# A change to a kernel

A Trainium2 kernel in raw Bass. Each change is traced through the code before it is run; then its result is given, and at the end why.

## The inputs

From the reference program:

~~~python
D_MODEL = 1024
BATCH = 1
SEQ = 128
DEPTH = 1
DEC_BATCH = 1
DEC_SEQ = 512
PAST_LEN = 128
GRID_W = 64
CONV_WIDTH = D_MODEL // 2
DN_HEADS = 4
DN_DK = (D_MODEL // 2) // DN_HEADS
DN_DV = (D_MODEL // 2) // DN_HEADS
DN_KEY = DN_HEADS * DN_DK
DN_VAL = DN_HEADS * DN_DV
CHUNK = 64
D_FF = 2816
N_MOD = 9
EPS = 1e-6
PROJ_DIM = 3 * CONV_WIDTH + 2 * DN_KEY + 2 * DN_VAL + 4 * DN_HEADS
SPLITS = [CONV_WIDTH, 2 * CONV_WIDTH, 3 * CONV_WIDTH,
          3 * CONV_WIDTH + 2 * DN_KEY + DN_VAL,
          3 * CONV_WIDTH + 2 * DN_KEY + 2 * DN_VAL]
kernel_name = "hybrid_conv_gdn_macaron_diffusion_step"
_drawn_inputs = setup_inputs
def setup_inputs(seed: int = 0) -> dict:
    key = jax.random.key(seed)
    ks = jax.random.split(key, 24)
    nrm = lambda k, shape, s: jax.random.normal(k, shape, jnp.float32) * s
    gain = lambda k, shape: 1.0 + 0.02 * jax.random.normal(k, shape, jnp.float32)
    dt = jnp.exp(jax.random.uniform(ks[15], (DEPTH, 2, DN_HEADS), jnp.float32,
                                    np.log(1e-3), np.log(1e-1)))
    return {
        "x_prompt": nrm(ks[0], (BATCH, SEQ, D_MODEL), 1.0),
        "x_sample": nrm(ks[1], (DEC_BATCH, DEC_SEQ, D_MODEL), 1.0),
        "state_dn_fwd": nrm(ks[2], (DEC_BATCH, DEPTH, DN_HEADS, DN_DK, DN_DV), 1.0),
        "state_dn_bwd": nrm(ks[3], (DEC_BATCH, DEPTH, DN_HEADS, DN_DK, DN_DV), 1.0),
        "c": nrm(ks[4], (DEC_BATCH, D_MODEL), 1.0),
        "c_ctx": nrm(ks[5], (D_MODEL,), 1.0),
        "w_ada": nrm(ks[6], (DEPTH, D_MODEL, N_MOD * D_MODEL), 0.5 * D_MODEL ** -0.5),
        "b_ada": nrm(ks[7], (DEPTH, N_MOD * D_MODEL), 0.02),
        "norm_ffn1": gain(ks[8], (DEPTH, D_MODEL)),
        "w_ffn1_in": nrm(ks[9], (DEPTH, D_MODEL, 2 * D_FF), D_MODEL ** -0.5),
        "w_ffn1_out": nrm(ks[10], (DEPTH, D_FF, D_MODEL), D_FF ** -0.5),
        "norm_mix": gain(ks[11], (DEPTH, D_MODEL)),
        "w_mix_in": nrm(ks[12], (DEPTH, D_MODEL, PROJ_DIM), D_MODEL ** -0.5),
        "conv_w": nrm(ks[13], (DEPTH, 3, CONV_WIDTH), 3 ** -0.5),
        "dn_conv_w": nrm(ks[14], (DEPTH, 3, 2 * DN_KEY + DN_VAL), 3 ** -0.5),
        "dn_a_log": jnp.log(jax.random.uniform(ks[16], (DEPTH, 2, DN_HEADS), jnp.float32, 1.0, 16.0)),
        "dn_dt_bias": dt + jnp.log(-jnp.expm1(-dt)),
        "dn_norm": gain(ks[17], (DEPTH, DN_DV)),
        "w_mix_out": nrm(ks[18], (DEPTH, CONV_WIDTH + DN_VAL, D_MODEL), (CONV_WIDTH + DN_VAL) ** -0.5),
        "norm_ffn2": gain(ks[19], (DEPTH, D_MODEL)),
        "w_ffn2_in": nrm(ks[20], (DEPTH, D_MODEL, 2 * D_FF), D_MODEL ** -0.5),
        "w_ffn2_out": nrm(ks[21], (DEPTH, D_FF, D_MODEL), D_FF ** -0.5),
        "norm_final": gain(ks[22], (D_MODEL,)),
    }
def setup_inputs(seed=0):
    import zlib
    import numpy as np
    out = dict(_drawn_inputs(seed))
    spreads = {}
    factors = {'state_dn_bwd': 2.887,
     'norm_ffn1': 8.0,
     'dn_norm': 64.0,
     'norm_ffn2': 21.738,
     'norm_final': 7.935}
    for name, (base, spread) in spreads.items():
        noise = np.random.default_rng([zlib.crc32(name.encode()), seed]).standard_normal(out[name].shape)
        drawn = base * np.exp(spread * noise) if base else spread * noise
        out[name] = __import__('jax').numpy.asarray(drawn.astype(out[name].dtype))
    for name, factor in factors.items():
        out[name] = (out[name] * factor).astype(out[name].dtype)
    return out
~~~

## The kernel

This version passes the check below. Parts that the changes do not touch are left out, as marked.

~~~python
from contextlib import ExitStack
import numpy as np
import concourse.bass as bass
from concourse import mybir
F32 = mybir.dt.float32
F32R = mybir.dt.float32r
BF16 = mybir.dt.bfloat16
ALU = mybir.AluOpType
ACT = mybir.ActivationFunctionType
P = 128
D = 1024
KD = D // P
TP, TS = 128, 512
T = TP + TS
TH = T // 2
NC = T // P
# ... lines 17 to 19 left out
HEADS = 4
CW = D // 2
# ... lines 22 to 25 left out
BS = 16
LEV0 = 4
LEVELS = 3
BPC = P // BS
GROUPS_DN = 2 * NC
HPL = BPC * (BS * P + BS)
PREP0 = 15
# ... lines 33 to 37 left out
U_MI = U_F1O + 3 * KD
U_MO = U_MI + 28
U_F2I = U_MO + KD
# ... lines 41 to 50 left out
C_ID, C_TRI, C_LEV, C_BLK = 0, P, 3 * P, 3 * P + 2 * LEVELS * P
C_NEG = C_BLK + P
C_SUB = C_NEG + 2 * P
NCONST = C_SUB + BS * BS
def constants():
# ... lines 56 to 58 left out
    for d in range(2):
        a, b = (j, i) if d == 0 else (i, j)
        out[:, C_TRI + d * P:C_TRI + (d + 1) * P] = a <= b
        for m in range(LEVELS):
            s = LEV0 + m
            joined = (a >> s) + 1 == (b >> s)
            c = C_LEV + (d * LEVELS + m) * P
            out[:, c:c + P] = -1.0 * (joined & ((b >> s) % 2 == 1))
        out[:, C_NEG + d * P:C_NEG + (d + 1) * P] = np.where(a <= b, 0.0, NEG)
    out[:, C_BLK:C_BLK + P] = j // BS == i // BS
    out[:, C_SUB:] = (np.eye(BS) - np.triu(np.ones((BS, BS)), 1)).reshape(1, -1)
    return out
def hybrid_layer(nc, x_prompt, x_sample, state_f, state_b, c, c_ctx, w_ada, b_ada, norm1, w1i, w1o, norm_mix,
                 w_mi, conv_w, dn_conv_w, a_log, dt_bias, dn_norm, w_mo, norm2, w2i, w2o, norm_f, consts,
                 y_prompt, y_sample, s_out_f, s_out_b):
    ctx = ExitStack()
    with ctx:
        sem = lambda name: ctx.enter_context(nc.semaphore(name))
        place = {"at": 16512}
        def sb(name, shape, dt, at=None):
            size = int(np.prod(shape[1:])) * (2 if dt == BF16 else 4)
            if at is None:
                at = place["at"]
                place["at"] += (size + 31) // 32 * 32
            return nc.alloc_sbuf_tensor_at(name, shape, dt, offset=at)
        x = sb("x", [P, KD, T], F32)
        at_h = place["at"]
        h_hi = sb("h_hi", [P, KD, T + 2], F32R)
        h_lo = sb("h_lo", [P, KD, T + 2], F32R)
        at_g = place["at"]
# ... lines 89 to 103 left out
        ident = sb("ident", [P, P], F32)
# ... lines 105 to 111 left out
        xin = sb("xin", [P, NC, D], F32, at=at_g)
        vrow = sb("vrow", [NROWS, P], F32, at=at_g + 20 * KB)
        brow = sb("brow", [9 * KD, P], F32, at=at_g + 20 * KB + 512)
        at_ada = at_g + (KF + 8) * 4 * T
# ... lines 116 to 119 left out
        assert at_ada + ADA * 8 * KB + 2048 + 1024 <= at_g + 2 * KF * 4 * T
        B = 4 * T
        qkv = sb("qkv", [P, 12, T], F32, at=at_g)
        zs = sb("zs", [P, 4, T], F32, at=at_g + 12 * B)
        yc = sb("yc", [P, 4, T], F32, at=at_g + 16 * B)
        ot = sb("ot", [P, HEADS, T], F32, at=at_g + 20 * B)
        wab = sb("wab", [P, KD, NAB], F32, at=at_g + 20 * B)
        wab_2 = sb("wab_2", [P, KD, 2, NAB], F32R, at=at_g + 20 * B + 512)
        abt = sb("abt", [2 * NAB, T + 2], F32, at=at_g + 20 * B + 1536)
        negf = sb("negf", [P, 2, P], F32, at=at_g + 22 * B)
        ktok = sb("ktok", [P, NC, CW], F32, at=at_g + 24 * B)
        vtok = sb("vtok", [P, NC, CW], F32, at=at_g + 28 * B)
        ss = sb("ss", [P, 4, T], F32, at=at_g + 36 * B)
        cc = sb("cc", [P, T], F32, at=at_g + 40 * B)
        uu = sb("uu", [P, T], F32, at=at_g + 41 * B)
        cv = sb("cv", [P, T], F32, at=at_g + 42 * B)
# ... lines 136 to 144 stand in the diff
            gsm[name] = sb("s_" + name, [P, 2, NC, HEADS], F32, at=off)
            off += 160
        off = at_g + 22 * B + 1024
        for name, width in (("ab", NC * NAB), ("adt", 16)):
            gsm[name] = sb(name, [P, width], F32, at=off)
            off += 4 * width
        spots = [at_g + 24 * B + 2048 * i for i in range(10)]
        per = lambda name: [sb(f"{name}{d}", [P, HEADS, P], F32, at=spots.pop(0)) for d in range(2)]
        DT = per("DT")
        gtri = DT
        Erow, LTp, QKp, qgp = per("Erow"), per("LTp"), per("QKp"), per("qgp")
        spots = [at_g + 20 * B + 2048 * i for i in range(2)]
# ... lines 157 to 163 stand in the diff
        kg, VN, VD, Sa, Sb, Sc = (per(n) for n in ("kg", "VN", "VD", "Sa", "Sb", "Sc"))
        keep = lambda name, n: nc.dram_tensor(name, [NC, 2, n], F32).ap()
        d_lt = keep("d_lt", HEADS * HPL)
        d_qk, d_qg, d_ke = keep("d_qk", P * CW), keep("d_qg", P * CW), keep("d_ke", P * CW)
        d_rt = nc.dram_tensor("d_rt", [NC, 2, 2, P * HEADS * BS], F32).ap()
# ... lines 169 to 175 stand in the diff
        yo_lo = sb("yo_lo", [P, 4, T], F32R, at=at_g + 28 * B)
        xg = sb("xg", [P, 2, T], F32, at=at_h + 2 * B)
        rfin = sb("rfin", [P, NC], F32, at=at_h + 5 * B)
        yo = sb("yo", [P, NC, D], F32, at=at_h + 8 * B)
        ps = [ctx.enter_context(nc.psum_tensor(f"ps{i}", [P, 512], F32)) for i in range(8)]
        acc = [[ps[2 * s][:, 0:TH], ps[2 * s + 1][:, 0:TH]] for s in (0, 1, 3)]
# ... lines 182 to 186 left out
        in_x, in_vec, in_wab, in_adt, in_tri, in_lev = (sem(n) for n in (
            "in_x", "in_vec", "in_wab", "in_adt", "in_tri", "in_lev"))
# ... lines 189 to 210 left out
        cv_rdy, qs_rdy, q2_rdy, ssm, ss_rdy, st_rdy, qn_rdy = (sem(n) for n in (
            "cv_rdy", "qs_rdy", "q2_rdy", "ssm", "ss_rdy", "st_rdy", "qn_rdy"))
        cc_rdy, u_rdy, uc_rdy, y_rdy, z_rdy = (sem(n) for n in ("cc_rdy", "u_rdy", "uc_rdy", "y_rdy", "z_rdy"))
        wab_h, wab_rdy, ab_mm, ab_ev, ab_tr, ab_rdy = (sem(n) for n in (
            "wab_h", "wab_rdy", "ab_mm", "ab_ev", "ab_tr", "ab_rdy"))
        tok_tr, tok_evA, tok_evB = sem("tok_tr"), sem("tok_evA"), sem("tok_evB")
        act_g, dve_g, gsum, gates = sem("act_g"), sem("dve_g"), sem("gsum"), sem("gates")
        pair = lambda n: [sem(f"{n}{d}") for d in range(2)]
        gtri_rdy, row_rdy, erow_rdy, rowm, kk_rdy, dt_rdy, lt_rdy, qk_rdy = (pair(n) for n in (
            "gtri_rdy", "row_rdy", "erow_rdy", "rowm", "kk_rdy", "dt_rdy", "lt_rdy", "qk_rdy"))
        nt_rdy, x_mm, xm_rdy, tr_mm, t_rdy, rr_rdy = (pair(n) for n in (
            "nt_rdy", "x_mm", "xm_rdy", "tr_mm", "t_rdy", "rr_rdy"))
        in_rt = [pair("in_rt_even"), pair("in_rt_odd")]
        st_lt, st_qk, st_rt, in_lt, in_qk = (pair(n) for n in (
            "st_lt", "st_qk", "st_rt", "in_lt", "in_qk"))
# ... lines 226 to 244 left out
        def _(sp):
# ... lines 246 to 288 left out
            def prep_store(g):
                n, d = divmod(g, 2)
                sp.wait_ge(lt_rdy[d], n + 1)
                sp.dma_start(view(d_lt[n, d], [[P, P], [HPL, HEADS], [1, P]]), LTp[d][:, :, :]).then_inc(st_lt[d], 16)
                sp.wait_ge(qk_rdy[d], n + 1)
                sp.dma_start(view(d_qk[n, d], [[CW, P], [1, CW]]), QKp[d][:, :, :]).then_inc(st_qk[d], 16)
                if n > 0:
                    sp.wait_ge(qg_rdy[d], n)
                    sp.dma_start(view(d_qg[n, d], [[CW, P], [1, CW]]), qgp[d][:, :, :]).then_inc(st_qk[d], 16)
                    sp.dma_start(view(d_ke[n, d], [[CW, P], [1, CW]]), kep[d][:, :, :]).then_inc(st_qk[d], 16)
            def batch(b):
                return [(n, d, 64 * d + 32 * (n % 2)) for n in range(2 * b, min(2 * b + 2, NC)) for d in range(2)]
            def pack(b):
                if b > 0:
                    sp.wait_ge(solved, b)
                for n, d, p0 in batch(b):
                    sp.wait_ge(st_lt[d], 16 * (n + 1))
                    sp.dma_start(sub["u"][p0:p0 + 32, :, :], view(d_lt[n, d], [[BS * P + BS, 32], [P, BS], [1, BS]])
                                 ).then_inc(pk_in, 16)
            def unpack(b):
                sp.wait_ge(solved, b + 1)
                for n, d, p0 in batch(b):
                    for kind in range(2):
                        src = sub["x" if kind == d else "xt"]
                        sp.dma_start(view(d_rt[n, d, kind], [[BS * BS, 32], [1, BS * BS]]), src[p0:p0 + 32, :, :]
                                     ).then_inc(st_rt[d], 16)
            for n in range(28):
                col = strip_col(n)
                load_w(U_MI + n, n % 2, w_mi_v[:, :, col:col + P], KD)
                if n == 1:
                    sp.wait_ge(mm_done, U_MI)
                    sp.dma_start(wab[:, :, :], w_mi_v[:, :, AB0:AB0 + NAB]).then_inc(in_wab, 16)
                    sp.dma_start(tri[:, :, :], consts[:, C_TRI:C_TRI + 2 * P].rearrange("p (a b) -> p a b", a=2)
                                 ).then_inc(in_tri, 16)
                    sp.dma_start(negf[:, :, :], consts[:, C_NEG:C_NEG + 2 * P].rearrange("p (a b) -> p a b", a=2)
                                 ).then_inc(in_tri, 16)
                    sp.dma_start(sub["mask"][:, :, :], consts[:, C_SUB:C_SUB + BS * BS].rearrange(
                        "p (a b) -> p a b", a=BS)).then_inc(in_tri, 16)
# ... lines 327 to 330 left out
                g = n - PREP0 - 4
                if g >= 0:
                    prep_store(g)
                if g == 3:
                    pack(0)
                if g == 6:
# ... lines 337 to 363 stand in the diff
                        sp.wait_ge(w_mm[d], n - 1)
                    sp.wait_ge(st_lt[d], 16 * (n + 1))
                    sp.dma_start(LT[d][:, :, :], view(d_lt[n, d], [[P, P], [HPL, HEADS], [1, P]])
                                 ).then_inc(in_lt[d], 16)
                    if n > 0:
                        sp.wait_ge(st_qk[d], 16 * (3 * n + 1))
                        sp.dma_start(ke[d][:, :, :], view(d_ke[n, d], [[CW, P], [1, CW]])).then_inc(in_lt[d], 16)
            def dn_load_o(n):
                for d in range(2):
                    if n > 0:
                        sp.wait_ge(o_mm[d], n)
                    sp.wait_ge(st_qk[d], 16 * (3 * n + 1))
                    sp.dma_start(QK[d][:, :, :], view(d_qk[n, d], [[CW, P], [1, CW]])).then_inc(in_qk[d], 16)
                    if n > 0:
# ... lines 378 to 383 stand in the diff
            for n in range(1, NC):
                dn_load_t(n)
                if n == NC - 2:
                    unpack(2)
                dn_load_o(n)
            for j in range(2, KD):
                load_w(U_MO + j, j % 2, w_mo_v[:, :, P * j:P * j + P], KD)
# ... lines 391 to 401 left out
        def _(pe):
# ... lines 403 to 425 left out
            def spread(m):
                pe.wait_ge(r_rdy, 2 * m + 1)
                for t in range(NC):
                    last = pe.matmul(ps[4 + t // 4][:, t % 4 * P:t % 4 * P + P], rms[:, t:t + 1].to_broadcast([P, P]),
                                     ident[:, :], start=True, stop=True)
                last.then_inc(sum_mm, 1)
            pe.wait_ge(in_vec, 11 * 16)
            pe.transpose(ps[0][:, 0:NROWS], vrow[:, :], ident[0:NROWS, 0:NROWS])
            pe.transpose(ps[0][:, P:P + 9 * KD], brow[:, :], ident[0:9 * KD, 0:9 * KD]).then_inc(vec_tr, 1)
            pe.wait_ge(in_x, 16 * NC)
            for n in range(10):
                if n >= 2:
                    pe.wait_ge((x_evA, x_evB)[n % 2], n // 2)
                for m in range(4):
                    k, t = divmod(4 * n + m, NC)
                    last = pe.transpose(ps[2 + n % 2][:, m * P:m * P + P], xin[:, t, k * P:k * P + P], ident[:, :])
# ... lines 442 to 448 left out
            def ada_turn(n, blocks):
# ... lines 450 to 452 left out
                for b in range(blocks):
                    last = pe.transpose(adat[:, b * P:b * P + P], ada_r[:, b * P:b * P + P], ident[:, :])
# ... lines 455 to 518 left out
            def row(n, d):
                pe.wait_ge(gtri_rdy[d], n + 1)
                if n > 0:
                    pe.wait_ge(dt_rdy[d], n)
# ... lines 523 to 528 left out
            def products(n, d):
                t = chunk(n, d) * P
                if n == 0 and d == 0:
                    pe.wait_ge(qn_rdy, 4)
                else:
                    pe.wait_ge(lt_rdy[1 - d], n + d)
                    pe.wait_ge(qk_rdy[1 - d], n + d)
                for h in range(HEADS):
                    kt = qkv[:, 4 + h, t:t + P]
                    pe.matmul(hs(ps[6], h), kt, kt, start=True, stop=True)
                    last = pe.matmul(hs(ps[7], h), kt, qkv[:, h, t:t + P], start=True, stop=True)
# ... lines 540 to 546 left out
            for n in range(2, 28):
# ... lines 548 to 568 left out
                if n == 12:
                    pe.wait_ge(ab_ev, 1)
                    for t in range(NC):
                        for i in range(2):
                            last = pe.matmul(ps[6][:, t * NAB:(t + 1) * NAB], abt[:, t * P:t * P + P],
                                             ident[0:2 * NAB, i * NAB:(i + 1) * NAB], start=i == 0, stop=i == 1)
# ... lines 575 to 579 left out
                        gv = gsm["g"][:, d].rearrange("p c h -> p (c h)")
                        pe.matmul(ps[7][:, 32 * d:32 * d + 20], tri[:, d, :], gv, start=True, stop=True)
                        last = pe.matmul(ps[7][:, 64 + 32 * d:64 + 32 * d + 20], ones_t, gv, start=True, stop=True)
                    last.then_inc(gsum, 1)
                g = n - PREP0 - 1
                if 0 <= g < GROUPS_DN:
                    mask_row(*divmod(g, 2))
# ... lines 587 to 607 stand in the diff
                pe.wait_ge(t_rdy[d], 3 * n + m + 1)
                if n > 0 or m > 0:
                    pe.wait_ge(xm_rdy[d], 3 * n + m)
                nt = (NTa, NTb)[(3 * n + m) % 2][d]
                for h in range(HEADS):
                    last = pe.matmul(hs(bank[d][3], h), nt[:, h, :], Tm[d][:, h, :], start=True, stop=True)
                last.then_inc(x_mm[d], 1)
            def level_tr(n, d, m):
# ... lines 616 to 620 left out
                for h in range(HEADS):
                    if m < LEVELS - 1:
# ... lines 623 to 633 left out
            def v_product(n, d):
# ... lines 635 to 637 left out
                for h in range(HEADS):
                    rhs = VD[d][:, h, :] if n > 0 else hs(vtok[:, chunk(n, d), :], h)
# ... lines 640 to 664 left out
            def o_spread(i):
# ... lines 666 to 669 left out
                elif i == 2:
                    pe.wait_ge(o_read[1], NC)
                elif i > 2:
                    pe.wait_ge(on_rdy, i - 2)
                for h in range(HEADS):
                    last = pe.matmul(hs(ps[4 + i % 3], h), rc[:, HEADS * i + h:HEADS * i + h + 1].to_broadcast([P, P]),
                                     ident[:, :], start=True, stop=True)
# ... lines 677 to 682 stand in the diff
                if n == NC - 1:
                    for i in range(EARLY):
                        o_squares(i)
                if n < NC - 1:
                    for d in range(2):
                        level_x(n + 1, d, 0)
                if n >= 0:
                    for d in range(2):
                        if n < NC - 1:
                            s_product(n, d)
                        o_product(n, d, s_of(n, d))
                if n < NC - 1:
                    for m in range(LEVELS):
# ... lines 696 to 701 stand in the diff
                            for d in range(2):
                                w_product(n + 1, d, s_of(n + 1, d))
            def pair_tile(k, wait=None):
                if wait is not None:
                    pe.wait_ge(yl_rdy, wait)
                hi, lo = (yc_hi, yc_lo) if k < 4 else (yo_hi, yo_lo)
# ... lines 708 to 715 left out
            def mix_out(j):
                s = j % 2
                pe.wait_ge(lo_ready, U_MO + j + 1)
# ... lines 719 to 726 left out
            pe.wait_ge(lo_ready, U_MO + 2)
# ... lines 728 to 754 left out
            def turn_y(j):
# ... lines 756 to 758 left out
                for t in range(NC):
                    last = pe.transpose(ps[6 + t // 4][:, t % 4 * P:t % 4 * P + P], xg[:, j % 2, t * P:t * P + P],
                                        ident[:, :])
# ... lines 762 to 769 left out
        def _(act):
            def split_hi(u, slot, kt, u_half, first=False):
                act.wait_ge(w_in[slot], 16 * u_half + 16)
                if not first:
                    act.wait_ge(mm_done, u - 1)
                nc.scalar.activation(w_hi[:, slot, 0:kt * P], w_raw[:, slot, 0:kt * P], ACT.Copy
                                     ).then_inc(hi_ready, 1)
# ... lines 777 to 786 left out
            act.dma_start(ident[:, :], consts[:, C_ID:C_ID + P]).then_inc(in_vec, 16)
            act.wait_ge(vec_tr, 1)
            nc.scalar.activation(vec[:, :], ps[0][:, 0:NROWS], ACT.Copy).then_inc(vec_rdy, 1)
            nc.scalar.activation(bada[:, :], ps[0][:, P:P + 9 * KD], ACT.Copy).then_inc(vec_rdy, 1)
# ... lines 791 to 795 left out
            for n in range(0, 10, 2):
                act.wait_ge(x_tr, n + 1)
                nc.scalar.activation(xf[:, n * 512:n * 512 + 512], ps[2][:, :], ACT.Copy).then_inc(x_evA, 1)
# ... lines 799 to 803 left out
            def ada_out(n, width):
# ... lines 805 to 807 left out
                nc.scalar.activation(ada_r[:, 0:width], adap[:, 0:width], ACT.Copy).then_inc(ada_row, 1)
# ... lines 809 to 815 left out
            def spread_out(m):
                act.wait_ge(sum_mm, 2 * m + 2)
                nc.scalar.activation(rinv[:, 0:4 * P], ps[4][:, :], ACT.Copy)
                nc.scalar.activation(rinv[:, 4 * P:T], ps[5][:, 0:P], ACT.Copy).then_inc(r_rdy, 1)
# ... lines 820 to 826 left out
            for u in range(2):
                split_hi(u, u, KD, 0, first=True)
# ... lines 829 to 837 left out
            def swiglu_in(i, u0, a0, i0):
                if not (isinstance(i, int) and i == 0):
                    split_hi(u0 + 2 * i + 1, 1, KD, u0 // 2 + i)
                split_hi(u0 + 2 * i + 2, 0, KD, u0 // 2 + i + 1)
# ... lines 842 to 852 left out
            def split_out(u0, q):
                k0, k1 = KO[q % 3] if q < 3 * KD else (0, KD)
                split_hi(u0 + q, q % 2, k1 - k0, (u0 + q) // 2)
# ... lines 856 to 868 left out
            split_hi(U_MI + 1, 1, KD, (U_MI + 1) // 2)
# ... lines 870 to 873 left out
            def split_mix(n):
                u = U_MI + n + 2
                if n < 26:
                    split_hi(u, n % 2, KD, u // 2)
# ... lines 878 to 881 left out
            for n in range(28):
                evicted = (acc_free[n % 2], A_MI // 2 + n // 2 + 1)
                if n == 8:
                    act.wait_ge(in_wab, 16)
                    nc.scalar.activation(wab_2[:, :, 0, :], wab[:, :, :], ACT.Copy).then_inc(wab_h, 1)
# ... lines 887 to 899 left out
                g = n - PREP0 - 1
                if 2 <= g < GROUPS_DN:
                    m, d = divmod(g, 2)
# ... lines 903 to 907 left out
                if 0 <= g < GROUPS_DN:
                    m, d = divmod(g, 2)
# ... lines 910 to 913 left out
                    last.then_inc(dt_rdy[d], 1)
                if 4 <= n <= 7:
                    act.wait_ge(ssm, n - 3)
                    for b in range(2):
                        last = nc.scalar.activation(ss[:, n - 4, PART[b]], sums[b], ACT.Copy)
                    last.then_inc(ss_rdy, 1)
                split_mix(n)
                if n < 12:
# ... lines 922 to 931 left out
                    nc.scalar.activation(qkv[:, tile, :], cv[:, :], ACT.Silu).then_inc(qs_rdy, 1)
                    if n < 4:
                        act.wait_ge(qs_rdy, n + 1)
                        nc.scalar.activation(ss[:, n, :], qkv[:, tile, :], ACT.Square).then_inc(q2_rdy, 1)
# ... lines 936 to 946 left out
                    act.wait_ge(ss_rdy, 4)
                    for k in range(4):
                        nc.scalar.activation(ss[:, k, :], ss[:, k, :], ACT.Sqrt, bias=eps[:, :]).then_inc(st_rdy, 1)
            def tok(t):
                act.wait_ge(tok_tr, 2 * t + 1)
                if t == 0:
# ... lines 953 to 963 stand in the diff
                    for m in range(LEVELS):
                        for d in range(2):
                            act.wait_ge(x_mm[d], 3 * (n + 1) + m + 1)
# ... lines 967 to 973 stand in the diff
                    for d, out in enumerate((s_out_f, s_out_b)):
                        act.wait_ge(s_rdy[d], 1)
                        act.dma_start(out[0, 0].rearrange("h k v -> k h v"), Sb[d][:, :, :]).then_inc(st_done, 16)
            def o_square(i):
                c0 = ODONE[i]
                if i >= 3:
                    act.wait_ge(osum, i - 2)
                nc.scalar.activation(osq[i % 3][:, :, :], ot[:, :, c0 * P:c0 * P + P], ACT.Square).then_inc(osq_rdy, 1)
            def o_root(i0, i1):
                act.wait_ge(osum, i1)
                nc.scalar.activation(rc[:, HEADS * i0:HEADS * i1], ps[7][:, HEADS * i0:HEADS * i1], ACT.Sqrt,
                                     bias=eps_o[:, :], scale=1.0 / P).then_inc(ort_rdy, 1)
            for d in range(2):
                act.wait_ge(o_read[d], NC - 1)
                act.wait_ge(st_rt[d], 32 * NC)
            for i in range(EARLY):
                o_square(i)
            act.wait_ge(y_rdy, 4)
            for k in range(4):
                nc.scalar.activation(yc_hi[:, k, :], yc[:, k, :], ACT.Copy).then_inc(yh_rdy, 1)
# ... lines 994 to 1000 left out
            for i in range(NC):
                c0 = ODONE[i]
                act.wait_ge(on_rdy, i + 1)
                nc.scalar.activation(yo_hi[:, :, c0 * P:c0 * P + P], ot[:, :, c0 * P:c0 * P + P], ACT.Copy
# ... lines 1005 to 1009 left out
            for j in range(1, KD):
                u = U_MO + j + 1
                split_hi(u, u % 2, KD, u // 2)
                after_mix(j - 1)
            split_hi(U_F2I + 1, 1, KD, (U_F2I + 1) // 2)
            after_mix(KD - 1)
            root(2)
            split_hi(U_F2I + 2, 0, KD, U_F2I // 2 + 1)
# ... lines 1018 to 1026 left out
            def copy_y(j):
                act.wait_ge(y_tr, j + 1)
                nc.scalar.activation(yo[:, 0:4, j * P:j * P + P], ps[6][:, :].rearrange("p (t f) -> p t f", t=4), ACT.Copy)
                nc.scalar.activation(yo[:, 4, j * P:j * P + P], ps[7][:, 0:P], ACT.Copy).then_inc(y_ev, 1)
# ... lines 1031 to 1042 left out
            for t in range(1, NC, 2):
                nc.scalar.activation(yo[:, t, :], yo[:, t, :], ACT.Copy, scale=rfin[:, t:t + 1]).then_inc(y_ev, 1)
        @block.vector
        def _(dve):
            link = seq(dve)
            def split_lo(u, slot, kt):
                dve.wait_ge(hi_ready, u + 1)
                nc.vector.tensor_tensor(w_lo[:, slot, 0:kt * P], w_raw[:, slot, 0:kt * P],
                                        w_hi[:, slot, 0:kt * P].bitcast(F32), ALU.subtract).then_inc(lo_ready, 1)
# ... lines 1052 to 1106 left out
            for u in range(2):
                split_lo(u, u, KD)
# ... lines 1109 to 1121 left out
            def swiglu_in(i, u0, a0, i0, a_slot=0):
                if not (isinstance(i, int) and i == 0):
                    split_lo(u0 + 2 * i + 1, 1, KD)
                dve.wait_ge(mm_done, u0 + 2 * i + 1)
                scaled(sa, a_slot, 0)
                split_lo(u0 + 2 * i + 2, 0, KD)
# ... lines 1128 to 1170 left out
            def split_out(u0, q):
                k0, k1 = KO[q % 3] if q < 3 * KD else (0, KD)
                split_lo(u0 + q, q % 2, k1 - k0)
# ... lines 1174 to 1186 left out
            split_lo(U_MI + 1, 1, KD)
# ... lines 1188 to 1239 left out
            def prepare(n, d):
                dve.wait_ge(kk_rdy[d], n + 1)
                dve.wait_ge(dt_rdy[d], n + 1)
# ... lines 1243 to 1249 left out
                last.then_inc(lt_rdy[d], 1)
                nc.vector.tensor_tensor(flat(QKp[d]), ps[7][:, :], flat(DT[d]), ALU.mult).then_inc(qk_rdy[d], 1)
            def sub_start(b):
                dve.wait_ge(pk_in, (64, 128, 160)[b])
                if b == 0:
                    dve.wait_ge(in_tri, 48)
                else:
                    dve.wait_ge(st_rt[0], 64 * b)
                    dve.wait_ge(st_rt[1], 64 * b)
                u, neg, xs, mask = (sub[n] for n in ("u", "n", "x", "mask"))
                half = P // 2
                nc.vector.tensor_tensor(neg[0:half, :, :], u[0:half, :, :], mask[0:half, :, :], ALU.mult)
                nc.vector.tensor_tensor(neg[half:P, :, :], u[half:P, :, :].rearrange("p a b -> p b a"),
                                        mask[half:P, :, :], ALU.mult)
                link(nc.vector.tensor_scalar(xs[:, :, :], mask[:, :, :], 0.0, None, ALU.max))
            def sub_rows(j1, j0):
                neg, xs, tmp = (sub[n] for n in ("n", "x", "tmp"))
                for j in range(j1, j0 - 1, -1):
                    w = BS - 1 - j
                    link(nc.vector.tensor_tensor(
                        tmp[:, 0:w, 0:w], neg[:, j:j + 1, j + 1:BS].to_broadcast([P, w, w]),
                        xs[:, j + 1:BS, j + 1:BS].rearrange("p k i -> p i k"), ALU.mult))
                    link(nc.vector.tensor_reduce(xs[:, j, j + 1:BS], tmp[:, 0:w, 0:w], mybir.AxisListType.X, ALU.add))
# ... lines 1273 to 1276 left out
            for n in range(28):
# ... lines 1278 to 1280 left out
                                            ).then_inc(wab_rdy, 1)
                if n == 10:
                    dve.wait_ge(in_tri, 48)
                    nc.vector.tensor_copy(negb[:, :, :], negf[:, :, :])
                    link(nc.vector.tensor_copy(identb[:, :], ident[:, :]))
                if n == 13:
# ... lines 1287 to 1292 stand in the diff
                    dve.wait_ge(ab_mm, 1)
                    for b in range(2):
                        last = nc.vector.tensor_tensor(abt[:, PARTW[b]], ps[4 + b][0:2 * NAB, 0:TH + 2 * b],
                                                       rinv[0:2 * NAB, PARTW[b]], ALU.mult)
                    link(last)
                    for g, t0, t1 in GROUPS:
# ... lines 1299 to 1307 left out
                elif n % 3 == 1:
                    dve.wait_ge(y_rdy, (n - 16) // 3)
# ... lines 1310 to 1312 left out
                if n < 26:
                    split_lo(U_MI + n + 2, n % 2, KD)
# ... lines 1315 to 1334 left out
                elif n % 3 == 0:
                    m = (n - 16) // 3
                    dve.wait_ge(acc_free[n % 2], A_MI // 2 + n // 2 + 1)
                    shifted(yc[:, m, :], cv).then_inc(y_rdy, 1)
                if 12 <= n < 16:
                    k = n - 12
                    dve.wait_ge(st_rdy, k + 1)
                    link(nc.vector.reciprocal(ss[:, k, :], ss[:, k, :]))
                    nc.vector.tensor_tensor(qkv[:, 4 + k, :], qkv[:, 4 + k, :], ss[:, k, :], ALU.mult
                                            ).then_inc(qn_rdy, 1)
                if n == 13:
                    gates_second()
                if n == PREP0 + 7:
# ... lines 1348 to 1366 stand in the diff
            def o_add(i):
                c0 = ODONE[i]
                dve.wait_ge(osq_rdy, i + 1)
                if i == 0:
                    dve.wait_ge(oq_rdy, HEADS)
                nc.vector.tensor_tensor(osq[i % 3][:, :, :], osq[i % 3][:, :, :], qkv[:, 0:4, c0 * P:c0 * P + P], ALU.add
                                        ).then_inc(oq_rdy, 1)
            for n in range(-1, NC):
                if n >= 0:
# ... lines 1376 to 1382 left out
                    if n == NC - 1:
# ... lines 1384 to 1390 left out
                        nc.vector.reciprocal(rc[:, 0:HEADS * EARLY], rc[:, 0:HEADS * EARLY]).then_inc(orr_rdy, 1)
                    for d in range(2):
# ... lines 1393 to 1408 left out
                            nc.vector.tensor_copy(dst, b3(bank[d][2])).then_inc(o_read[d], 1)
                        else:
                            if c0 == 0:
                                dve.wait_ge(o_read[0], 1)
                            else:
                                dve.wait_ge(o_read[1 - d], (NC - c0 if d == 0 else c0) + 1)
# ... lines 1415 to 1420 stand in the diff
                                nc.vector.tensor_tensor(flat(Tm[d]), flat(Tm[d]), bank[d][0][:, :], ALU.add
                                                        ).then_inc(t_rdy[d], 1)
                            R = Rm[(n + 1) % 2][d]
                            dve.wait_ge(rr_rdy[d], 4 * (n + 1) + m + 1)
                            nc.vector.tensor_tensor(flat(R), flat(R), bank[d][2][:, :], ALU.add).then_inc(rr_rdy[d], 1)
                        if m == 1 and n >= 0:
                            for d in range(2):
                                c0 = chunk(n + 1, d)
                                dve.wait_ge(w_mm[d], n + 1)
                                if n > 0:
                                    dve.wait_ge(v_mm[d], n + 1)
                                nc.vector.tensor_tensor(flat(VD[d]), vtok[:, c0, :], bank[d][1][:, :], ALU.subtract
# ... lines 1433 to 1438 stand in the diff
                        if i == 5:
                            sub_end()
            def o_low(i):
                c0 = ODONE[i]
                dve.wait_ge(yh_rdy, 4 + i + 1)
                nc.vector.tensor_tensor(yo_lo[:, :, c0 * P:c0 * P + P], ot[:, :, c0 * P:c0 * P + P],
# ... lines 1445 to 1464 left out
            nc.vector.reciprocal(rc[:, HEADS * EARLY:], rc[:, HEADS * EARLY:]).then_inc(orr_rdy, 1)
# ... lines 1466 to 1474 left out
            for j in range(KD):
                u = U_MO + j + 1
                if j > 0:
                    split_lo(u, u % 2, KD)
                    after_mix(j - 1)
                residual(1, j, U_MO + j + 1, j % 2, KD + j)
                if j == 0:
                    shift_columns(2)
            split_lo(U_F2I + 1, 1, KD)
            after_mix(KD - 1)
            invert(2)
            split_lo(U_F2I + 2, 0, KD)
# ... lines 1487 to 1504 left out
        def _(pool):
# ... lines 1506 to 1510 left out
            def decayed_qk(n, d):
                c0 = chunk(n, d)
                pool.wait_ge(erow_rdy[d], n)
                pool.wait_ge(qn_rdy, 4)
                if n > 1:
                    pool.wait_ge(st_qk[d], 16 * (3 * n - 2))
                nc.gpsimd.tensor_tensor(qgp[d][:, :, :], qkv[:, 0:4, c0 * P:c0 * P + P], Erow[d][:, :, :], ALU.mult)
                nc.gpsimd.tensor_tensor(kep[d][:, :, :], qkv[:, 4:8, c0 * P:c0 * P + P], Erow[d][:, :, :], ALU.mult
                                        ).then_inc(qg_rdy[d], 1)
            for g in range(GROUPS_DN + 1):
                n, d = divmod(g, 2)
                if g < GROUPS_DN:
                    if n > 0:
                        pool.wait_ge(lt_rdy[d], n)
                        pool.wait_ge(qk_rdy[d], n)
                    nc.gpsimd.tensor_tensor(gtri[d][:, :, :], rep(tri[:, d, :]), bc(G["g"], d, chunk(n, d)), ALU.mult
                                            ).then_inc(gtri_rdy[d], 1)
                if g > 2:
                    decayed_qk(*divmod(g - 1, 2))
            pool.wait_ge(z_rdy, 4)
            nc.gpsimd.tensor_tensor(zs[:, :, :], zs[:, :, :], vec[:, R_DNN:R_DNN + 1].rearrange(
# ... lines 1532 to 1537 stand in the diff
                return nc.gpsimd.tensor_tensor(dst[:, :, :].rearrange("p h (b c) -> p h b c", c=BS),
                                               src.to_broadcast([P, HEADS, BPC, BS]), blk4, ALU.mult)
            def mask(n, d, m):
                i = 3 * n + m
                if m == 0:
                    pool.wait_ge(in_lt[d], 16 * (2 * n + 1))
                if i > 1:
                    pool.wait_ge(x_mm[d], i - 1)
                nc.gpsimd.tensor_tensor((NTa, NTb)[i % 2][d][:, :, :], LT[d][:, :, :],
                                        rep(lev[:, LEVELS * d + m, :]), ALU.mult).then_inc(nt_rdy[d], 1)
            for n in range(NC):
                for d in range(2):
                    pool.wait_ge(in_rt[n % 2][d], 32 * (n // 2 + 1))
                    if n > 0:
                        pool.wait_ge(x_mm[d], 3 * n)
                    expand(Tm[d], n, d, 1).then_inc(t_rdy[d], 1)
                    mask(n, d, 0)
                for d in range(2):
                    if n > 0:
                        pool.wait_ge(rr_rdy[d], 4 * n)
                    if n > 1:
                        pool.wait_ge(v_mm[d], n - 1)
                    expand(Rm[n % 2][d], n, d, 0).then_inc(rr_rdy[d], 1)
# ... lines 1561 to 1566 stand in the diff
                    kt = ktok[:, chunk(n, d), :].rearrange("p (h j) -> p h j", h=HEADS)
                    if n < NC - 1:
                        if n > 0:
                            pool.wait_ge(s_mm[d], n)
                        nc.gpsimd.tensor_tensor(kg[d][:, :, :], kt, bc(G["kgs"], d, chunk(n, d)), ALU.mult
                                                ).then_inc(kg_rdy[d], 1)
            pool.wait_ge(o_read[0], NC - 1)
            pool.wait_ge(o_read[1], NC - 1)
            for i in range(EARLY):
# ... lines 1576 to 1582 left out
def kernel(**inputs):
# ... lines 1584 to 1587 left out
    for name in _INS:
        a = np.ascontiguousarray(inputs[name])
        arrays[f"in_{name}"] = a
        args.append(nc.dram_tensor(f"in_{name}", a.shape, mybir.dt.from_np(a.dtype), kind="ExternalInput").ap())
    arrays["in_consts"] = constants()
    args.append(nc.dram_tensor("in_consts", (P, NCONST), F32, kind="ExternalInput").ap())
    for i, shape in enumerate(_OUTS):
        args.append(nc.dram_tensor(f"out_{i}", shape, F32, kind="ExternalOutput").ap())
# ... lines 1596 to 1598 left out
~~~

## The check

Each version is built for the chip and then run in the instruction-level simulator with its race detector on. The run must end, and the outputs must be finite and agree with the reference within bounds. A version can fail by a data race, a semaphore race, a deadlock, NaN or inf, wrong values, a read of memory that it has not written, or a refusal by the build. The simulator fills memory that was never written with NaN and refuses most reads of bytes that still belong to an earlier tile.

## Change 1, to the kernel above

~~~diff
--- before.py
+++ after.py
@@ -136,9 +136,9 @@
         tri = sb("tri", [P, 2, P], F32, at=at_g + 43 * B)
         negb = sb("negb", [P, 2, P], BF16, at=at_g + 43 * B + 1024)
         identb = sb("identb", [P, P], BF16, at=at_g + 43 * B + 1536)
-        lev = sb("lev", [P, 2 * LEVELS, P], F32, at=at_g + 40 * B)
-        blk = sb("blk", [P, P], F32, at=at_g + 40 * B + 3072)
-        rt16 = [sb(f"rt16_{d}", [P, 2, 2, HEADS * BS], F32, at=at_g + 40 * B + 3584 + 1024 * d) for d in range(2)]
+        lev = sb("lev", [P, 2 * LEVELS, P], F32, at=at_g + 36 * B)
+        blk = sb("blk", [P, P], F32, at=at_g + 36 * B + 3072)
+        rt16 = [sb(f"rt16_{d}", [P, 2, 2, HEADS * BS], F32, at=at_g + 36 * B + 3584 + 1024 * d) for d in range(2)]
         gsm = {}
         off = at_sa
         for name in ("g", "beta", "gc", "ngc", "gt", "gl", "kgs", "t1", "t2", "t3"):
@@ -157,7 +157,7 @@
         kep = per("kep")
         sub = {name: sb("sub_" + name, [P, BS, BS], F32, at=at_g + 32 * B + 1024 * i)
                for i, name in enumerate(("u", "n", "x", "xt", "tmp", "mask"))}
-        spots = [at_h + 2048 * i for i in range(20)] + [at_g + 36 * B + 2048 * i for i in range(5)] + \
+        spots = [at_h + 2048 * i for i in range(20)] + [at_g + 40 * B + 2048 * i for i in range(5)] + \
                 [at_g + 32 * B + 6144 + 2048 * i for i in range(2)] + [at_g + 8 * B + 2048 * i for i in range(5)]
         NTa, NTb, Tm, QK, qg, Xm, LT, ke = (per(n) for n in ("NTa", "NTb", "Tm", "QK", "qg", "Xm", "LT", "ke"))
         Rm = [per("Rm0_"), per("Rm1_")]
@@ -169,7 +169,7 @@
         def view(t, dims):
             return bass.AP(tensor=t.tensor, offset=t.offset, ap=dims)
         osq = [sb(f"osq{i}", [P, HEADS, P], F32, at=at_g + 32 * B + 2048 * i) for i in range(3)]
-        rc = sb("rc", [P, NC * HEADS], F32, at=at_g + 40 * B + 5632)
+        rc = sb("rc", [P, NC * HEADS], F32, at=at_g + 36 * B + 5632)
         yc_hi = sb("yc_hi", [P, 4, T], F32R, at=at_g + 4 * B)
         yo_hi = sb("yo_hi", [P, 4, T], F32R, at=at_g + 8 * B)
         yc_lo = sb("yc_lo", [P, 4, T], F32R, at=at_g + 24 * B)
@@ -337,27 +337,31 @@
                     unpack(0)
                 if g == 7:
                     pack(1)
+                if n == 18:
+                    sp.wait_ge(qn_rdy, 4)
+                    sp.dma_start(lev[:, :, :], consts[:, C_LEV:C_LEV + 2 * LEVELS * P].rearrange("p (a b) -> p a b", b=P)
+                                 ).then_inc(in_lev, 16)
+                    sp.dma_start(blk[:, :], consts[:, C_BLK:C_BLK + P]).then_inc(in_lev, 16)
             prep_store(9)
             w_mo_v = w_mo[0].rearrange("(k p) f -> p k f", p=P)
             for j in range(2):
                 load_w(U_MO + j, j % 2, w_mo_v[:, :, P * j:P * j + P], KD)
-            unpack(1)
-            pack(2)
-            sp.wait_ge(y_rdy, 4)
-            sp.dma_start(lev[:, :, :], consts[:, C_LEV:C_LEV + 2 * LEVELS * P].rearrange("p (a b) -> p a b", b=P)
-                         ).then_inc(in_lev, 16)
-            sp.dma_start(blk[:, :], consts[:, C_BLK:C_BLK + P]).then_inc(in_lev, 16)
+            def load_rt(n, d):
+                sp.wait_ge(st_rt[d], 32 * (n + 1))
+                for kind in range(2):
+                    sp.dma_start(rt16[d][:, n % 2, kind, :].rearrange("p (h c) -> p h c", h=HEADS),
+                                 view(d_rt[n, d, kind], [[BS, P], [P * BS, HEADS], [1, BS]])
+                                 ).then_inc(in_rt[n % 2][d], 16)
+            for d in range(2):
+                load_rt(0, d)
             sp.wait_ge(mm_done, U_MO)
             def dn_load_t(n):
                 for d in range(2):
                     if n > 1:
                         sp.wait_ge(t_rdy[d], 3 * (n - 2) + 1)
                         sp.wait_ge(rr_rdy[d], 4 * (n - 2) + 1)
-                    sp.wait_ge(st_rt[d], 32 * (n + 1))
-                    for kind in range(2):
-                        sp.dma_start(rt16[d][:, n % 2, kind, :].rearrange("p (h c) -> p h c", h=HEADS),
-                                     view(d_rt[n, d, kind], [[BS, P], [P * BS, HEADS], [1, BS]])
-                                     ).then_inc(in_rt[n % 2][d], 16)
+                    if n > 0:
+                        load_rt(n, d)
                     if n > 0:
                         sp.wait_ge(nt_rdy[d], 3 * n)
                     if n > 1:
@@ -378,6 +382,8 @@
                         sp.dma_start(qg[d][:, :, :], view(d_qg[n, d], [[CW, P], [1, CW]])).then_inc(in_qk[d], 16)
             dn_load_t(0)
             dn_load_o(0)
+            unpack(1)
+            pack(2)
             sp.wait_ge(tok_tr, 10)
             for d, state in enumerate((state_f, state_b)):
                 sp.dma_start(Sc[d][:, :, :], state[0, 0].rearrange("h k v -> k h v")).then_inc(in_s[d], 16)
@@ -587,21 +593,25 @@
                     products(*divmod(g, 2))
                 if 0 <= g + 1 < GROUPS_DN:
                     row(*divmod(g + 1, 2))
-            for n in range(10):
-                t, isv = divmod(n, 2)
-                if n == 0:
+            def tokens(t):
+                if t == 0:
                     pe.wait_ge(qs_rdy, 12)
-                if n < 2:
                     acc_wait(A_MO // 2, 0)
-                else:
-                    pe.wait_ge((tok_evA, tok_evB)[n % 2], n // 2)
-                for h in range(HEADS):
-                    last = pe.transpose(ps[n % 2][:, h * P:h * P + P],
-                                        qkv[:, (8 if isv else 4) + h, t * P:t * P + P], ident[:, :])
-                last.then_inc(tok_tr, 1)
+                    for d in range(2):
+                        pe.wait_ge(dt_rdy[d], NC)
+                for isv in range(2):
+                    if t > 0:
+                        pe.wait_ge((tok_evA, tok_evB)[isv], t)
+                    for h in range(HEADS):
+                        last = pe.transpose(ps[1 + 4 * isv][:, h * P:h * P + P],
+                                            qkv[:, (8 if isv else 4) + h, t * P:t * P + P], ident[:, :])
+                    last.then_inc(tok_tr, 1)
+            tokens(0)
+            tokens(1)
             acc_wait(A_MO // 2, 1)
-            pe.wait_ge(tok_evA, 5)
-            pe.wait_ge(tok_evB, 5)
+            for d in range(2):
+                pe.wait_ge(lt_rdy[d], NC)
+                pe.wait_ge(qk_rdy[d], NC)
             bank = [[ps[4 * d + i] for i in range(4)] for d in range(2)]
             def level_x(n, d, m):
                 pe.wait_ge(nt_rdy[d], 3 * n + m + 1)
@@ -677,6 +687,9 @@
                 last.then_inc(ob_mm, 1)
             s_of = lambda n, d: {0: None, 1: Sc[d], 2: Sa[d], 3: Sc[d], 4: Sa[d]}[n]
             for n in range(-1, NC):
+                if n == 0:
+                    pe.wait_ge(tok_evA, NC)
+                    pe.wait_ge(tok_evB, NC)
                 if n >= 0:
                     for d in range(2):
                         v_product(n, d)
@@ -696,6 +709,8 @@
                         for d in range(2):
                             if m > 0:
                                 level_x(n + 1, d, m)
+                        if n < 0:
+                            tokens(2 + m)
                         for d in range(2):
                             level_tr(n + 1, d, m)
                         if m == 1 and n >= 0:
@@ -953,11 +968,9 @@
                     for d in range(2):
                         act.wait_ge(st_lt[d], 16 * NC)
                         act.wait_ge(st_qk[d], 16 * (3 * NC - 2))
-                nc.scalar.activation(ktok[:, t, :], ps[0][:, :], ACT.Copy).then_inc(tok_evA, 1)
-            for t in range(NC):
-                tok(t)
-            for j in range(2):
-                split_hi(U_MO + j, j, KD, U_MO // 2)
+                nc.scalar.activation(ktok[:, t, :], ps[1][:, :], ACT.Copy).then_inc(tok_evA, 1)
+            tok(0)
+            tok(1)
             bank = [[ps[4 * d + i] for i in range(4)] for d in range(2)]
             for n in range(-1, NC):
                 if n < NC - 1:
@@ -967,7 +980,11 @@
                             if 3 * (n + 1) + m > 0:
                                 act.wait_ge(tr_mm[d], 3 * (n + 1) + m)
                             nc.scalar.activation(flat(Xm[d]), bank[d][3][:, :], ACT.Copy).then_inc(xm_rdy[d], 1)
+                        if n < 0:
+                            tok(2 + m)
                 if n == 0:
+                    for j in range(2):
+                        split_hi(U_MO + j, j, KD, U_MO // 2)
                     for h in range(HEADS):
                         nc.scalar.activation(qkv[:, h, :], qkv[:, h, :], ACT.Square, scale=P * EPS ** 0.5
                                              ).then_inc(oq_rdy, 1)
@@ -1287,6 +1304,9 @@
                     gates_first()
                 if 0 <= n - PREP0 - 2 < GROUPS_DN:
                     prepare(*divmod(n - PREP0 - 2, 2))
+                if n == PREP0 + 11:
+                    sub_start(1)
+                    sub_rows(BS - 2, 5)
                 if n == 15:
                     gates_third()
                 if n == 12:
@@ -1348,19 +1368,18 @@
                     sub_start(0)
                     sub_rows(BS - 2, 0)
                     sub_end()
-                if n == PREP0 + 10:
-                    sub_start(1)
-                    sub_rows(BS - 2, 0)
+                if n == PREP0 + 11:
+                    sub_rows(4, 0)
                     sub_end()
-            for t in range(NC):
+            def tok(t):
                 dve.wait_ge(tok_tr, 2 * t + 2)
                 if t == 0:
                     for d in range(2):
                         dve.wait_ge(st_lt[d], 16 * NC)
                         dve.wait_ge(st_qk[d], 16 * (3 * NC - 2))
-                nc.vector.tensor_copy(vtok[:, t, :], ps[1][:, :]).then_inc(tok_evB, 1)
-            for j in range(2):
-                split_lo(U_MO + j, j, KD)
+                nc.vector.tensor_copy(vtok[:, t, :], ps[5][:, :]).then_inc(tok_evB, 1)
+            tok(0)
+            tok(1)
             bank = [[ps[4 * d + i] for i in range(4)] for d in range(2)]
             b3 = lambda t: t[:, :].rearrange("p (h j) -> p h j", h=HEADS)
             s_of = lambda n, d: {0: None, 1: Sc[d], 2: Sa[d], 3: Sc[d], 4: Sa[d]}[n]
@@ -1415,6 +1434,8 @@
                             nc.vector.tensor_tensor(dst, dst, b3(bank[d][2]), ALU.add).then_inc(o_read[d], 1)
                 if n < NC - 1:
                     for m in range(LEVELS):
+                        if n < 0:
+                            tok(2 + m)
                         for d in range(2):
                             dve.wait_ge(tr_mm[d], 3 * (n + 1) + m + 1)
                             if m < LEVELS - 1:
@@ -1433,6 +1454,8 @@
                                                         ).then_inc(wt_rdy[d], 1)
                         i = 3 * n + m
                         if i == 0:
+                            for j in range(2):
+                                split_lo(U_MO + j, j, KD)
                             sub_start(2)
                         if 0 <= i < 5:
                             sub_rows(BS - 2 - 3 * i, BS - 4 - 3 * i)
@@ -1532,6 +1555,7 @@
                 "p (a b) -> p a b", a=1).to_broadcast([P, HEADS, T]), ALU.mult).then_inc(oz_rdy, 1)
             pool.wait_ge(in_lev, 32)
             pool.wait_ge(mm_done, U_MO)
+            pool.wait_ge(tok_tr, 1)
             blk4 = blk[:, :].rearrange("p (a b c) -> p a b c", a=1, b=BPC).to_broadcast([P, HEADS, BPC, BS])
             def expand(dst, n, d, kind):
                 src = rt16[d][:, n % 2, kind, :].rearrange("p (h a c) -> p h a c", h=HEADS, a=1)
@@ -1561,6 +1585,7 @@
                     mask(n, d, 1)
                 if n == 0:
                     pool.wait_ge(tok_evA, NC)
+                    pool.wait_ge(y_rdy, 4)
                 for d in range(2):
                     mask(n, d, 2)
                 for d in range(2):
~~~

### Trace

1. Hunks in diff order.
- Addresses: `lev`, `blk`, `rt16` move from 40B to 36B. The five spots at 36B move to 40B, and `rc` goes to 36B+5632.
- SP: `lev` and `blk` loads move to n == 18 behind `qn_rdy` 4. A new `load_rt` is called for n = 0 early, and `unpack(1)`, `pack(2)` move after `dn_load_o(0)`.
- PE: the ten transposes become `tokens(t)` on ps[1] and ps[5]. Tokens 0 and 1 run up front and `tokens(2 + m)` runs inside pass n = -1. The `tok_evA`/`tok_evB` waits for 5 move to n == 0.
- ACT: `tok(0)`, `tok(1)` up front, `tok(2 + m)` inside pass -1, and `split_hi(U_MO + j)` at n == 0.
- DVE: sub block 1 is split into two pieces at n == 26. `tok` is spread likewise, and `split_lo(U_MO + j)` moves to i == 0.
- Pool: adds `tok_tr` 1 before the loop, and `y_rdy` 4 next to the existing `tok_evA` wait.

2. Addresses. B = 2560. `lev` takes 36B+0..3072, `blk` ..3584, the two `rt16` ..5632, `rc` ..5712. All lie in `ss` (36B..40B, one k per 2560 bytes). The spots list hands 20 slots to NTa..ke and the two Rm, so the five at 40B go to kg0, kg1, VN0, VN1, VD0. They cover cc, uu, cv, and from 40B+7680 tri, negb, identb, ending at 44B.

3. Does the early `lev` load overwrite a live `ss`? The last printed use is `qkv[:, 4 + k, :]` times `ss[:, k, :]` at DVE n = 12..15, each with `.then_inc(qn_rdy, 1)`. `sp.wait_ge(qn_rdy, 4)` therefore follows all four. DVE n = 15 needs weights up to U_MI+17, and SP at n = 18 has already issued those, so no cycle arises. `load_rt(0, d)` comes later on SP, and its bytes are covered by the same wait.

4. Do kg0 and kg1 overwrite live cc or uu? Pool writes them after `tok_evA` 5 and `y_rdy` 4. The last `shifted(yc[:, m, :], cv)` is at n = 27 with m = 3, the fourth `y_rdy`. Some readers of cc and uu are in left-out lines, but the convolution work ends with that increment. VD0 is written by DVE after `w_mm`, which PE issues after its gate and mask matmuls. No fault appears in the printed lines.

5. `load_rt(0, d)` waits for `st_rt[d]` 32. `unpack(0)` has issued four stores on that semaphore (64), so by the count alone 32 can be a mixture of stores for n = 0 and n = 1. The Trainium skill's DMA page says that DMA completion is not FIFO per issuing engine. Previously `unpack(1)` waited for `solved` 2 first, which follows the DVE wait for 64. This is a suspicion on the chip. The old n = 2 load had the same form (96 of 128), so whether the race detector objects is not settled by the lines.

6. DVE n = 26: can `sub_start(1)` be met? It waits for `pk_in` 128 and `st_rt` 64. `pack(1)` is issued by SP at n = 26 (g = 7) and needs `lt_rdy` of group 7, produced at DVE n = 24. `unpack(0)` was issued at SP n = 25. SP n = 26 needs nothing from DVE n = 26. `prep_store(9)` needs `prepare(9)`, which stands ahead of `sub_start(1)` at the same n. These waits can be met, and the two `sub_rows` calls cover j = 14..5 and 4..0.

7. Banks. `tokens(0)` waits for `acc_wait(A_MO // 2, 0)`, covering ps[1], and `dt_rdy` NC for both d. The rows evacuated by that semaphore sit in left-out lines, so the ps[5] claim cannot be fully read. In pass -1 the printed products use bank[d][3] and the DVE adds use bank[d][0] and bank[d][2]; ps[1] and ps[5] are bank[d][1], first needed for W and V from n = 0.

8. Now the new token positions against the Pool waits. PE in pass n = -1:
- before the m loop: `level_x(0, d, 0)`;
- m = 0: `tokens(2)`, then `level_tr(0, d, 0)`;
- m = 1: `level_x(0, d, 1)`, `tokens(3)`, then `level_tr`;
- m = 2: `level_x(0, d, 2)`, then `tokens(4)`.
Each `level_x` begins with `pe.wait_ge(nt_rdy[d], 3 * n + m + 1)`, that is 1, 2, 3 for m = 0, 1, 2.

9. Who raises `nt_rdy`? Pool's `mask`, once per (n, d, m), by `.then_inc(nt_rdy[d], 1)`. Pool order for n = 0: expand Tm and `mask(0, d, 0)`, expand Rm, `mask(0, d, 1)`, then `if n == 0: pool.wait_ge(tok_evA, NC)`, then `pool.wait_ge(y_rdy, 4)`, and only then `mask(0, d, 2)`. When Pool reaches that wait, `nt_rdy[d]` is 2.

10. Can `tok_evA` reach NC = 5 there? It is raised only in `tok(t)`, once per t. ACT runs `tok(0)`, `tok(1)`, then in pass -1 `tok(2)` after x_mm 1, `tok(3)` after x_mm 2, and `tok(4)` after `act.wait_ge(x_mm[d], 3)`. So after m = 1 the count is 4. The fifth needs x_mm[d] = 3, raised by `level_x(0, d, 2)`. It also needs `tok_tr` 9, from `tokens(4)`, which PE places after `level_x(0, d, 2)`.

11. Closing the chain: Pool waits for tok_evA 5; ACT's `tok(4)` waits for x_mm 3; PE's `level_x(0, 0, 2)` waits for nt_rdy[0] = 3; that increment is Pool's `mask(0, 0, 2)`, standing behind the tok_evA wait on the same in-order queue. Is there another source for any of these? The names occur in `mask`, `level_x` and `tok` with counts that match one increment per call (3n+m+1, t). Before the change all five tokens were evacuated ahead of the level loop, so this Pool wait needed nothing from the levels. The cycle is independent of timing.

12. Others join it: SP stands at `sp.wait_ge(tok_tr, 10)`, and DVE at `tok(4)` waiting for tok_tr 10. Neither can break it. Pool's new `tok_tr` 1 and `y_rdy` 4 are harmless: PE issues `tokens(0)` without Pool's later work, and y_rdy 4 comes at DVE n = 27.

13. Weighing: the Pool, ACT, PE cycle is certain on every schedule, in the first level pass at m = 2. The mixed `st_rt` wait of step 5 would be met earlier but is only possible, and the kernel relied on that form before. The forecast is that the run stops with PE at nt_rdy 3, ACT at x_mm 3 and Pool at tok_evA 5, a deadlock.

Verdict before the run: it deadlocks (chance of passing: 3 in 100).

### Result

The version deadlocked.

~~~text
DeadlockException: Deadlock detected!
simulate(): machine quiescent with 6 timeline(s) still parked — deadlock:
  Core 0: ACT waits for PE, PE waits for PL, PL waits for ACT.
  The program has branches, so an instruction said to be still to come may never run.
  Core 0: ACT is stuck at I-8030 (EventSemaphore, just before kernel.py:982): x_mm0 (Sem190) is 2 and must be >= 3. PE I-4689 (Matmult, kernel.py:623) would add 1, but comes 4 instructions after I-4685, where PE is stuck; 12 more instructions would add to it.
  Core 0: PE is stuck at I-4685 (EventSemaphore, just before kernel.py:623): nt_rdy0 (Sem188) is 2 and must be >= 3. PL I-10327 (TensorTensor, kernel.py:1570) would add 1, but comes 1 instruction after I-10326, where PL is stuck; 12 more instructions would add to it.
  Core 0: PL is stuck at I-10326 (EventSemaphore, just before kernel.py:1570): tok_evA (Sem166) is 4 and must be >= 5. ACT I-8036 (Activation, kernel.py:971) would add 1, but comes 4 instructions after I-8030, where ACT is stuck.
  Core 0: DVE is stuck at I-9594 (TensorCopy, kernel.py:1380): tok_tr (Sem165) is 8 and must be >= 10. PE I-4701 (Matmult, kernel.py:606) would add 1, but comes 13 instructions after I-4685, where PE is stuck; 1 more instruction would add to it.
  Core 0: SP is stuck at I-601 (DMACopy, kernel.py:389): tok_tr (Sem165) is 8 and must be >= 10. PE I-4701 (Matmult, kernel.py:606) would add 1, but comes 13 instructions after I-4685, where PE is stuck; 1 more instruction would add to it.
~~~

## Trying a fix

Steps 9 to 11 name the ring of x_mm0 at 2, nt_rdy0 at 2 and tok_evA at 4. `mask(0, d, 2)` must precede both Pool waits. ACT's `split_hi` has the same slip against DVE's i == 0 `split_lo`, and step 5's mixed `st_rt` count is also mended.

~~~diff
--- before.py
+++ after.py
@@ -348,5 +348,5 @@
                 load_w(U_MO + j, j % 2, w_mo_v[:, :, P * j:P * j + P], KD)
             def load_rt(n, d):
-                sp.wait_ge(st_rt[d], 32 * (n + 1))
+                sp.wait_ge(st_rt[d], 32 * min(n // 2 * 2 + 2, NC))
                 for kind in range(2):
                     sp.dma_start(rt16[d][:, n % 2, kind, :].rearrange("p (h c) -> p h c", h=HEADS),
@@ -983,7 +983,8 @@
                         if n < 0:
                             tok(2 + m)
-                if n == 0:
+                if n < 0:
                     for j in range(2):
                         split_hi(U_MO + j, j, KD, U_MO // 2)
+                if n == 0:
                     for h in range(HEADS):
                         nc.scalar.activation(qkv[:, h, :], qkv[:, h, :], ACT.Square, scale=P * EPS ** 0.5
@@ -1584,9 +1585,9 @@
                     expand(Rm[n % 2][d], n, d, 0).then_inc(rr_rdy[d], 1)
                     mask(n, d, 1)
+                for d in range(2):
+                    mask(n, d, 2)
                 if n == 0:
                     pool.wait_ge(tok_evA, NC)
                     pool.wait_ge(y_rdy, 4)
-                for d in range(2):
-                    mask(n, d, 2)
                 for d in range(2):
                     kt = ktok[:, chunk(n, d), :].rearrange("p (h j) -> p h j", h=HEADS)
~~~

The masks read neither `ktok` nor `kg`, so `nt_rdy` reaches 3 and `tok(4)` can run. Left at n == 0, `split_hi` would follow ACT's wait for x_mm 6, which needs t_rdy 6 from DVE behind `split_lo`; the move opens that ring. The `st_rt` counts become 64, 64, 128, 128, 160, all issued before their waits. The remaining risk is a race between the moved buffers and accesses in left-out lines. Chance of passing: 77 in 100.

The patched version passed the check.

The run confirms that the patched kernel ends without deadlock and within the bounds; it was not run on a chip. The patch cures both rings and keeps the change. No run tested the `split_hi` move or the `st_rt` counts alone. "`mask(0, d, 2)` must precede both Pool waits" is too wide: DVE raises `y_rdy` 4 at n = 27 without it. The n = 0 `load_rt` now waits for the n = 1 stores too. For the second ring, a DVE `split_lo` placed after the m = 1 adds of pass n = 0, which raise t_rdy to 6, would also do.

## Why change 1 failed

Each engine runs its own list in order, so a wait is met only if none of the increments that it still needs is queued behind a stop that depends on it. The rule comes from the code. ACT's five `tok(t)` ahead of its level loop protected the Pool wait before the change, and its `split_hi` ahead of that loop protected DVE's `split_lo`. A chip would hang too: the Trainium skill's page "Debugging Trainium Hangs" names unsatisfiable semaphore waits as a cause (not run).

The trace in hindsight. The forecast of the deadlock was right, and steps 8 to 11 decided it; step 12 also holds for SP and DVE. Step 1 lists the moves of `split_hi` and `split_lo`, but no later step checks them, so the trace missed the second cycle, at n = 0.

Step 4 on cc and uu, step 6 on SP at n = 26 and step 7 on ps[5] rest partly on left-out lines; the check raised no objection there in the patched version. Step 5's doubt about the n = 0 load: SP had passed that load when the first run ended in the deadlock, and no race on `st_rt` was reported; the patched version mixes no counts. Its loads wait for every store issued so far, except at n = 1, where 64 of 128 is safe because `unpack(1)` issues its stores only after `solved` 2, which follows DVE's wait for 64. The kernel before the change passed the check with the mixed form at n = 2 (96 of 128).

To carry over. When work that raises a semaphore is moved into or past a loop of handshakes, take every wait for its counts on other engines, and check that no instruction queued behind that wait is needed for the loop to reach the increment.
